# A change to a kernel

A Trainium2 kernel in raw Bass. Each change is traced through the code before it is run; then its result is given, and at the end why.

## The inputs

From the reference program:

~~~python
D_MODEL = 1024
BATCH = 1
SEQ = 512
DEPTH = 2
NSA_HEADS = 8
NSA_KV_HEADS = 2
NSA_GROUP = NSA_HEADS // NSA_KV_HEADS
HEAD_DIM = 64
ROPE_DIMS = HEAD_DIM // 4
ROPE_THETA = 500000.0
CMP_BLOCK = 32
CMP_STRIDE = 16
CMP_HIDDEN = 2 * HEAD_DIM
SLC_BLOCK = 64
SLC_TOPK = 16
WINDOW = 512
Q_BLOCK = 128
SLC_Q_CHUNK = 32
NSA_WIDTH = NSA_HEADS * HEAD_DIM
KV_WIDTH = NSA_KV_HEADS * HEAD_DIM
S5_WIDTH = 256
S5_GROUP_CH = 16
S5_GROUPS = S5_WIDTH // S5_GROUP_CH
S5_STATE = 64
N_BRANCHES = 2
N_EXPERT_GROUPS = 4
EXPERTS_PER_GROUP = 8
N_EXPERTS = N_EXPERT_GROUPS * EXPERTS_PER_GROUP
EXPERT_TOP_K = 2
EXPERT_FF = 512
MOE_BLOCK = 128
RMS_EPS = 1e-6
NEG_BIG = -1e30
IN_COLS = NSA_WIDTH + 6 * KV_WIDTH + 3 * NSA_HEADS + S5_WIDTH + N_BRANCHES * D_MODEL
kernel_name = 'hybrid_nsa_s5_hiermoe_trunk'
~~~

The reference program's inputs, by name, type and shape:

~~~text
x: float32 [1, 512, 1024]
positions: int32 [1, 512]
norm_mix: float32 [2, 1024]
norm_ffn: float32 [2, 1024]
w_in: float32 [2, 1024, 3608]
q_gain: float32 [2, 64]
k_gain: float32 [2, 64]
cmp_k_pos: float32 [2, 32, 64]
cmp_k_w1: float32 [2, 2048, 128]
cmp_k_w2: float32 [2, 128, 64]
cmp_v_pos: float32 [2, 32, 64]
cmp_v_w1: float32 [2, 2048, 128]
cmp_v_w2: float32 [2, 128, 64]
s5_a_re: float32 [2, 16, 64]
s5_a_im: float32 [2, 16, 64]
s5_log_dt: float32 [2, 16]
s5_b_re: float32 [2, 16, 64, 16]
s5_b_im: float32 [2, 16, 64, 16]
s5_c_re: float32 [2, 16, 16, 64]
s5_c_im: float32 [2, 16, 16, 64]
s5_d: float32 [2, 256]
s5_glu: float32 [2, 256, 512]
proj_nsa: float32 [2, 512, 1024]
proj_s5: float32 [2, 256, 1024]
w_out: float32 [2, 1024, 1024]
router_group: float32 [2, 1024, 4]
router_group_bias: float32 [2, 4]
router_expert: float32 [2, 1024, 32]
router_expert_bias: float32 [2, 32]
expert_gate: float32 [2, 32, 1024, 512]
expert_up: float32 [2, 32, 1024, 512]
expert_down: float32 [2, 32, 512, 1024]
~~~

## The kernel

This version passes the check below. Parts that the changes do not touch are left out, as marked.

~~~python
from contextlib import ExitStack
import itertools
import numpy as np
import concourse.bass as bass
from concourse import mybir
F32 = mybir.dt.float32
I32 = mybir.dt.int32
BF16 = mybir.dt.bfloat16
ALU = mybir.AluOpType
ACT = mybir.ActivationFunctionType
AX = mybir.AxisListType
P = 128
D = 1024
S = 512
NT = S // P
KD = D // P
# ... lines 17 to 30 left out
NE = 32
FF = 512
KF = FF // P
CAP = 64
NROOT = 16
PAIRS = NE // 2
# ... lines 37 to 44 left out
PI_2 = float(np.float32(np.float64(int((TWO_PI - PI_1) * 2 ** 21)) / 2 ** 21))
PI_3 = float(np.float32(TWO_PI - PI_1 - PI_2))
PI_MAX = 3.1415925
ROUND = 12582912.0
GATES = [0, 1, 2, 3, 8, 9, 10, 11, 12, 13, 14, 15, 4, 5, 6, 7]
CHUNKS = ([("w_in", C_Q, KD, CW), ("w_in", C_Q + CW, KD, CW), ("w_in", C_KS, KD, CW), ("w_in", C_U, KD, CW),
           ("w_in", C_KC, KD, CW)]
# ... lines 52 to 58 stand in the diff
RING_AT = [0, 1, 2] + [3, 3] + [3, 2] + [0, 2] * (FAST // 2) + [1, 0, 2]
def chunk_before(c):
    if c == C_FAST + FAST:
# ... lines 62 to 115 left out
def trunk(nc, a, out):
    with ExitStack() as ctx:
        def sb(name, shape, dt=F32):
            return ctx.enter_context(nc.sbuf_tensor(name, shape, dt))
        sems = {"mix": [], "exp": []}
        def sem(name, part="mix"):
            s = ctx.enter_context(nc.semaphore(name))
            if part:
                sems[part].append(s)
            return s
# ... lines 126 to 132 left out
        arena = sb("arena", [P, 130 * KB])
        decay = sb("decay", [P, NST])
        def view(at_kb, *shape):
            n = int(np.prod(shape))
            v = arena[:, int(at_kb * KB):int(at_kb * KB) + n]
            names = "abcd"[:len(shape)]
            if len(shape) == 1:
                return v
            return v.rearrange(f"p ({' '.join(names)}) -> p {' '.join(names)}", **dict(zip(names, shape)))
# ... lines 142 to 158 left out
        xg = view(96, KD, 2 * CAP)
        xrow = view(100, D + NROOT)
# ... lines 161 to 211 left out
        w_o = view(64, 2, KD, 512)
        xT = view(96, 2, KD, P)
        rt = view(104.25, 8, NE)
# ... lines 215 to 222 stand in the diff
        before_h = sb("before_h", [P, P], BF16)
        ones_h = sb("ones_h", [P, P], BF16)
        member = sb("member", [P, NT, NE], BF16)
        iota_i = h[:, 3, 0:P].bitcast(I32)
        iota_f = sb("iota_f", [P, P])
        row_f = sb("row_f", [P, NT, 2])
# ... lines 229 to 244 left out
        g_ffn = sb("g_ffn", [P, KD])
# ... lines 246 to 263 left out
        rscale = sb("rscale", [P, 2, GRP])
        rs = sb("rs", [P, 12, NT])
        place = sb("place", [P, 9, NT, 2])
# ... lines 267 to 272 stand in the diff
        halves = sb("halves", [P, 2, NT])
        slot_root = halves[:, 0, 0:1]
        MAXR = S // CAP
        x_rows = nc.dram_tensor("x_rows", (S, D + NROOT), F32, kind="Internal").ap()
        y_rows = nc.dram_tensor("y_rows", (2 * S, D), F32, kind="Internal").ap()
        cnt = sb("cnt", [P, 13])
        rounds = sb("rounds", [P, 2], I32)
        bank = ctx.enter_context(nc.psum_tensor("bank", [P, 8, 512], F32))
# ... lines 281 to 288 left out
        exp_clear = sem("exp_clear", None)
        pe_left = sem("pe_left", None)
        x_tile = [sem(f"x_tile{t}", None) for t in range(NT)]
        exp_chain = sem("exp_chain", "exp")
# ... lines 293 to 350 left out
        w_o_in = [sem(f"w_o_in{i}") for i in range(2)]
        route_in = sem("route_in")
        route_w = sem("route_w")
# ... lines 354 to 361 stand in the diff
        shares_copied = sem("shares_copied", "exp")
        y_blank = sem("y_blank", "exp")
        y_near = sem("y_near", "exp")
        diag_ready = sem("diag_ready", "exp")
# ... lines 366 to 368 left out
        rounds_ready = sem("rounds_ready", "exp")
        slot_in = [sem(f"slot_in{i}", "exp") for i in range(NSLOT)]
        gate_free = sem("gate_free", "exp")
        up_free = sem("up_free", "exp")
        down_free = sem("down_free", "exp")
        x_out = sem("x_out", "exp")
        slot_copied = sem("slot_copied", "exp")
        row_copied = sem("row_copied", "exp")
        yslot_free = sem("yslot_free", "exp")
        rows_in = sem("rows_in", "exp")
        xt_done = sem("xt_done", "exp")
        xg_ready = sem("xg_ready", "exp")
        silu_done = sem("silu_done", "exp")
        act_ready = sem("act_ready", "exp")
        at_done = sem("at_done", "exp")
        at_ready = sem("at_ready", "exp")
        y_ready = sem("y_ready", "exp")
        y_out = sem("y_out", "exp")
        half_done = sem("half_done", "exp")
        comb_step = sem("comb_step", "exp")
        y_tok = [sem(f"y_tok{i}", "exp") for i in range(NT)]
# ... lines 390 to 393 left out
        EMPTY = 4096
# ... lines 395 to 435 left out
            def do(self, ins):
                self(ins)
                self.sync()
        def wait_reg(eng, s, value):
            eng.wait_ge(s, value)
            eng.sem_inc(tick, 1)
        def leave(eng, s):
            eng.drain().then_inc(s, 1)
        def enter(eng, s, l):
            wait_reg(eng, s, l + 1)
# ... lines 446 to 456 left out
        def _(pool):
# ... lines 458 to 490 left out
            pool.sem_inc(mix_clear, 1)
            pool.sem_inc(exp_clear, 1)
            with pool.Fori(0, DEPTH) as l:
# ... lines 494 to 547 left out
                def gather(idx):
                    pool.indirect_dma_start(xrow, None, x_rows[:, :], bass.IndirectOffsetOnAxis(ap=idx, axis=0),
                                            bounds_check=S - 1, oob_is_err=False).then_inc(rows_in, 16)
                def scatter(idx):
                    pool.indirect_dma_start(y_rows[:, :], bass.IndirectOffsetOnAxis(ap=idx, axis=0), yslot, None,
# ... lines 553 to 559 stand in the diff
                for s in sems["mix"]:
                    pool.sem_clear(s)
                pool.sem_inc(mix_clear, 1)
                pool.wait_ge(y_blank, 32)
                pool.wait_ge(rounds_ready, 1)
                earlier = pool.value_load(rounds[0:1, 1:2], min_val=0, max_val=PAIRS * (MAXR - 1))
                with pool.Fori(0, earlier + (PAIRS - 2)) as it:
                    wait_reg(pool, xg_ready, it * 3 + 7)
                    pool.tensor_copy(slot_tok[:, :], table[:, 1, bass.ds(it + 2, 1)]).then_inc(slot_copied, 1)
                    wait_reg(pool, slot_copied, it + 1)
                    gather(slot_tok[:, :])
                    wait_reg(pool, y_ready, it * 2 + 4)
                    pool.tensor_copy(slot_row[:, :], table[:, 0, bass.ds(it, 1)]).then_inc(row_copied, 1)
                    wait_reg(pool, row_copied, it + 1)
                    scatter(slot_row[:, :])
                    wait_reg(pool, y_out, it * 16 + 16)
                    pool.sem_inc(yslot_free, 1)
                wait_reg(pool, y_ready, earlier * 2 + 2 * (PAIRS - 2) + 4)
                pool.tensor_copy(slot_row[:, :], table[:, 0, bass.ds(earlier + (PAIRS - 2), 1)]).then_inc(row_copied, 1)
                wait_reg(pool, row_copied, earlier + (PAIRS - 1))
# ... lines 580 to 586 stand in the diff
                    pool.sem_clear(s)
                pool.sem_inc(exp_clear, 1)
        @block.sync
        def _(sp):
            sp.dma_start(x[:, 0, :], a["x"][0][0:P, :]).then_inc(x_tile[0], 16)
            with sp.Fori(0, DEPTH) as l:
                def small(s, dst, src):
                    sp.dma_start(dst, src, allow_slow_non_contiguous=True).then_inc(s, 16)
                def weights(c):
                    name, col, k, n = CHUNKS[c]
                    if chunk_before(c) is not None:
                        sp.wait_ge(*last_use(chunk_before(c)))
                    dst = ring[RING_AT[c]].rearrange("p (k n) -> p k n", k=k)
                    if name == "proj_nsa":
                        src = lay(name, l)[:, col:col + n].rearrange("(j g d) n -> j d g n", j=KVH, g=GRP)
                        for j in range(KVH):
                            for g in range(GRP):
                                sp.dma_start(dst[DH * j:DH * j + DH, g, :], src[j, :, g, :]).then_inc(ring_in[RING_AT[c]], 16)
                    else:
                        src = lay(name, l)[:, col:col + n].rearrange("(k p) n -> p k n", p=P)
                        sp.dma_start(dst, src).then_inc(ring_in[RING_AT[c]], 16)
                enter(sp, mix_clear, l)
# ... lines 609 to 612 left out
                wait_reg(sp, pe_left, l + 1)
                sp.dma_start(w_last, lay("w_in", l)[:, C_KS + CW:C_KS + 2 * CW + 24].rearrange("(k p) n -> p k n", p=P))\
# ... lines 615 to 635 left out
                small(route_in, g_ffn[:, :], lay("norm_ffn", l).rearrange("(p k) -> p k", p=P))
# ... lines 637 to 642 left out
                enter(sp, exp_clear, l)
                rows = y_rows.rearrange("(s k) d -> s k d", k=2)
                for k in range(2):
                    sp.dma_start(rows[:, k, :], a["x"][0]).then_inc(y_blank, 16)
                for c in range(5, len(CHUNKS)):
                    weights(c)
                def load(i, pair, last=False):
                    w = a["expert_" + KINDS[i % 6 // 2]]
                    if by_halves(i % LOADS, last):
                        n = KD * FF // 2
                        src = w[bass.ds(l * NE + 2 * pair, 2), :, :].rearrange("o (p k) n -> p o (k n)", p=P)
                        d = sp.dma_start(half_of(i).rearrange("p e k n -> p e (k n)"), src[:, :, n * (i % 2):n * (i % 2) + n])
                    else:
                        src = w[bass.ds(l * NE + 2 * pair + i % 2, 1), :, :]
                        d = sp.dma_start(slot_of(i), src.rearrange("o (p k) n -> p (o k) n", p=P))
# ... lines 658 to 660 left out
                sp.wait_ge(o_evac, 8)
                for c in range(2):
                    cols = slice(512 * c, 512 * c + 512)
                    sp.dma_start(w_o[:, c], lay("w_out", l)[:, cols].rearrange("(k p) n -> p k n", p=P))\
                      .then_inc(w_o_in[c], 16)
                sp.wait_ge(sT_ready, 2)
                sp.wait_ge(half_sum, len(HALF_SUMS))
                for i in range(2):
                    load(i, 0)
                sp.wait_ge(merged, KD)
                for i in range(2, 7):
                    load(i, i // 6)
                sp.wait_ge(out_mm, 2 * NT - 1)
# ... lines 674 to 682 stand in the diff
                earlier = sp.value_load(rounds[0:1, 1:2], min_val=0, max_val=PAIRS * (MAXR - 1))
                def refill(j, base, pair, last=False):
                    i = j % LOADS
                    prev = last_load(i) if j >= LOADS else j - NSLOT
                    if KINDS[prev % 6 // 2] == "down":
                        wait_reg(sp, down_free, base + (prev // 6 + 1))
                    else:
                        done = prev % 2 + 1 if by_halves(prev, last) else 2
                        wait_reg(sp, freed(prev), base * 2 + (prev // 6 * 2 + done))
                    load(i, pair, last)
                with sp.Fori(0, nb * (PAIRS // BODY) - 1) as q:
                    for j in range(NSLOT, LOADS + NSLOT):
                        refill(j, q * BODY, (q * BODY + j // 6) % PAIRS)
                for j in range(NSLOT, LOADS):
                    refill(j, earlier + (PAIRS - BODY), PAIRS - BODY + j // 6, True)
                wait_reg(sp, up_free, earlier * 2 + 2 * (PAIRS - 1))
                wait_reg(sp, y_out, earlier * 16 + 16 * (PAIRS - 1))
                for t in range(NT):
                    sp.dma_start(ytok[t], y_rows[2 * P * t:2 * P * t + 2 * P, :].rearrange("(p k) d -> p k d", k=2))\
                      .then_inc(y_tok[t], 16)
                wait_reg(sp, gate_free, earlier * 2 + 2 * PAIRS)
                leave(sp, left_exp)
            for t in range(NT):
                sp.wait_ge(x_tile[t], 16 * (DEPTH + 1))
                sp.dma_start(out[0][P * t:P * t + P, :], x[:, t, :]).then_inc(out_sem, 16)
            sp.wait_ge(out_sem, 16 * NT)
        N_S5_IN = 16 * (2 + 2 + 2 + 2 + 1)
        @block.tensor
        def _(pe):
# ... lines 712 to 714 left out
            def turn(t):
                pe.wait_ge(norm["mix", "h"], t + 1)
                for q in range(2):
# ... lines 718 to 720 left out
                    for k in range(4):
                        m = pe.transpose(bank[:, 4 + i % 4, P * k:P * k + P],
                                         h[:, t, P * (4 * q + k):P * (4 * q + k) + P], ident[:, :])
# ... lines 724 to 977 left out
            def turn_x(t, c):
# ... lines 979 to 981 left out
                for k in range(4):
                    r = pe.transpose(bank[:, 4 + c, P * k:P * k + P], x[:, t, 512 * c + P * k:512 * c + P * k + P], ident[:, :])
                r.then_inc(xt_turned, 1)
            def logits(t, c):
                pe.wait_ge(xt_copied, 2 * t + c + 1)
                if c == 0:
                    pe.wait_ge(route_w, 1)
                    if t >= 2:
                        pe.wait_ge(slots_ready, 4 * (t - 1))
# ... lines 991 to 1002 left out
                        r = pe.matmul(bank[:, 6 + t % 2, 96:96 + NE], ones_h[:, :], member[:, i, :],
                                      start=(i == 0), stop=(i == NT - 1))
                r.then_inc(prefix_mm, 1)
# ... lines 1006 to 1017 stand in the diff
                    out_part(t, 0, 0, 2)
                    if t:
                        turn_x(t - 1, 0)
# ... lines 1021 to 1035 left out
                    else:
                        out_part(t, 1, 3, KD)
                    if t:
                        tabulate(t - 1)
# ... lines 1040 to 1050 stand in the diff
                        r = pe.transpose(bank[:, k // 4, P * (k % 4):P * (k % 4) + P],
                                         xrow[:, k:D:KD], ident[:, :])
                        if k % 4 == 3:
                            r.then_inc(xt_done, 1)
                def keep_turning(n):
                    for i in range(n):
                        pe.matmul(bank[:, i % 2, 0:CW], ident[:, :], w_r.rearrange("p k n -> p (k n)")[:, 0:CW], start=True, stop=True)
                def both(dst, moving, first, cols, n, half=None, second_half=None):
                    for k in range(n) if half is None else range(n // 2 * half, n // 2 * half + n // 2):
                        if k == n // 2 and second_half is not None:
                            wait_reg(pe, xg_ready, second_half)
# ... lines 1062 to 1066 left out
                def pair(pp, base, last):
                    it = base + pp
# ... lines 1069 to 1072 left out
                    def matrix(dst, first, free, second_half=None):
                        if by_halves(first, last):
                            for half in range(2):
                                landed(first + half)
                                both(dst, xg, first, slice(0, FF), KD, half, second_half).then_inc(free, 1)
                        else:
                            landed(first, first + 1)
                            both(dst, xg, first, slice(0, FF), KD, None, second_half).then_inc(free, 2)
                    wait_reg(pe, xg_ready, it * 3 + 2)
                    matrix(bank[:, 2, :], 6 * pp, gate_free, it * 3 + 4)
                    matrix(bank[:, 3, :], 6 * pp + 2, up_free)
                    if last:
                        pe.wait_ge(shares_ready, 1)
                        for t in range(NT):
                            r = pe.transpose(bank[:, 7, P * t:P * t + P], share[:, t, :], ident[:, :])
# ... lines 1088 to 1094 stand in the diff
                        r = pe.transpose(bank[:, 6, P * f:P * f + P], hid[:, f:FF:KF], ident[:, :])
                    r.then_inc(at_done, 1)
                    if last:
                        keep_turning(3)
                    wait_reg(pe, at_ready, it + 1)
                    for rows in range(2) if last else (None,):
                        landed(*((6 * pp + 4, 6 * pp + 5) if rows is None else (6 * pp + 4 + rows,)))
                        for half in range(2):
                            if rows != 1:
                                wait_reg(pe, y_ready, it * 2 + (1 + half))
                            r = both(bank[:, 4 + half, :], actT, 6 * pp + 4, slice(512 * half, 512 * half + 512), KF, rows)
# ... lines 1106 to 1116 stand in the diff
                for pp in range(BODY):
                    pair(pp, earlier + (PAIRS - BODY), pp == BODY - 1)
                pe.wait_ge(shares_copied, 1)
                for t, half in NEAR:
                    by_products = l == DEPTH - 1 and t == NT - 1
                    if t == 0:
                        wait_reg(pe, y_ready, earlier * 2 + (2 * PAIRS + 1 + half))
# ... lines 1124 to 1132 left out
                    if l + 1 < DEPTH and (t, half) == NEAR[-2]:
                        enter(pe, mix_clear, l + 1)
# ... lines 1135 to 1137 left out
            for i in range(4):
                pe.matmul(bank[:, 3, :], ident[:, :], bbw.rearrange("p i t c -> p (i t c)"), start=True, stop=True)
            pe.wait_ge(pool_const, N_POOL)
            pe.wait_ge(dve_const, N_DVE_CONST)
            pe.sem_inc(pe_left, 1)
            for l in range(DEPTH):
                filled[:] = [0, 0]
                if l == 0:
                    enter(pe, mix_clear, l)
# ... lines 1147 to 1189 left out
                    if n + 1 < len(UNITS):
                        scores(n + 1)
                    values(n)
# ... lines 1193 to 1201 stand in the diff
        @block.scalar
        def _(act):
            def square(l, t):
# ... lines 1205 to 1216 left out
            def ffn_norm(t):
                ffn_square(t, 0)
                for c in range(2 if t < NT - 1 else 1):
# ... lines 1220 to 1222 left out
                    act.activation(xT[:, t % 2, 4 * c:4 * c + 4, :].rearrange("p k t -> p (k t)"), bank[:, 4 + c, :], ACT.Copy)\
# ... lines 1224 to 1226 left out
                act.dma_start(x_rows[P * t:P * t + P, 0:D], x[:, t, :]).then_inc(x_out, 16)
# ... lines 1228 to 1230 left out
                act.dma_start(x_rows[P * t:P * t + P, D:D + NROOT], row_root[:, t, :]).then_inc(x_out, 16)
            def evac(g):
# ... lines 1233 to 1236 left out
                if kind == "u":
                    for j in range(4):
                        for i in range(S5L):
                            r = act.activation(us5[CH * (S5L - 1 - i):CH * (S5L - i), 4 * g[1] + j, :],
                                               b[CH * j:CH * j + CH, i:S:S5L], ACT.Copy)
                elif kind in ("kc", "vc"):
                    o = 1 if kind == "vc" else 0
                    for hh in range(KVH):
                        rows = slice(DH * hh, DH * hh + DH)
                        for e in range(2):
                            r = act.activation(k2[DH * e:DH * e + DH, o, hh, :], b[rows, e:S:2], ACT.Copy)
                elif kind == "tok":
                    if g[1] == 5:
                        act.activation(gsig[:, g[2], :], b[:, CW:CW + 24], ACT.Copy).then_inc(ng_copied, 1)
                    r = act.activation(raw[:, g[2], CW * (g[1] - 2):CW * (g[1] - 1)], b[:, 0:CW], ACT.Copy)
                elif kind == "hid":
                    r = act.activation(ghid[:, :], b[:, 0:P], ACT.Gelu_apprx_tanh)
                elif kind == "th":
                    r = act.activation(gcmp.rearrange("p c n -> p (c n)"), b[:, 0:P], ACT.Copy)
                elif kind == "cmp":
                    if g[1] == 0:
                        r = act.activation(kcraw[0:NCMP, :], b[0:NCMP, 0:P], ACT.Copy)
# ... lines 1259 to 1310 left out
            def exp(n, i):
# ... lines 1312 to 1322 left out
            def evac_prob(n, kt):
# ... lines 1324 to 1328 left out
                act.activation(pT[:, c % 4, 0:w], bank[:, 4, 0:w], ACT.Copy).then_inc(evac_act, 1)
# ... lines 1330 to 1344 left out
            for l in range(DEPTH):
# ... lines 1346 to 1399 left out
                for i in range(4):
                    exp(0, i)
                for n in range(len(UNITS)):
# ... lines 1403 to 1405 left out
                    for i in range(4):
                        if n + 1 < len(UNITS):
                            exp(n + 1, i)
# ... lines 1409 to 1411 left out
                        evac_heads(n)
                for step in range(2 * len(UNITS), 2 * len(UNITS) + 4):
                    evac_fills(step)
# ... lines 1415 to 1425 stand in the diff
                act.sem_inc(yslot_free, 1)
                with act.Fori(0, nb * PAIRS) as it:
                    wait_reg(act, gate_free, it * 2 + 2)
                    act.activation(hid, bank[:, 2, :], ACT.Silu, scale=slot_root).then_inc(silu_done, 1)
                    wait_reg(act, at_done, it + 1)
                    act.activation(actT.rearrange("p a b -> p (a b)"), bank[:, 6, :], ACT.Copy).then_inc(at_ready, 1)
                    wait_reg(act, half_done, it + 1)
                    wait_reg(act, yslot_free, it + 1)
                    act.activation(yslot[:, 0:512], bank[:, 4, :], ACT.Copy).then_inc(y_ready, 1)
                    wait_reg(act, down_free, it + 1)
                    act.activation(yslot[:, 512:1024], bank[:, 5, :], ACT.Copy).then_inc(y_ready, 1)
                leave(act, left_exp)
        @block.vector
        def _(dve):
            TT, TS, STT = dve.tensor_tensor, dve.tensor_scalar, dve.scalar_tensor_tensor
            def bc(ap, n):
                shape = list(ap.shape)
                return ap.unsqueeze(len(shape)).broadcast_to(shape + [n])
# ... lines 1444 to 1446 left out
            def reduce_angle(link, src, k, sin_in, cos_in, last):
                link.do(TS(k, src, 1.0 / TWO_PI, ROUND, ALU.mult, ALU.add))
                link.do(TS(k, k, ROUND, None, ALU.subtract))
                link.do(STT(sin_in, k, -PI_1, src, ALU.mult, ALU.add))
                link.do(STT(sin_in, k, -PI_2, sin_in, ALU.mult, ALU.add))
                link.do(STT(sin_in, k, -PI_3, sin_in, ALU.mult, ALU.add))
                link.do(TS(cos_in, sin_in, np.pi / 2, None, ALU.add))
                link.do(TS(k, cos_in, float(np.pi), TWO_PI, ALU.is_gt, ALU.mult))
# ... lines 1455 to 1460 left out
            for i in range(HALF):
                m = dve.memset(invf[:, i:i + 1], float(inv[i]))
            m.then_inc(dve_const, 1)
            for i in range(NE):
                m = dve.memset(desc[:, i:i + 1], float(NE - i))
            m.then_inc(dve_const, 1)
            for i in range(8):
                m = dve.memset(thr[:, i:i + 1], float(CAP * (i + 1)))
# ... lines 1469 to 1472 left out
            def angles():
# ... lines 1474 to 1478 left out
                link0.do(TT(ang, bc(posf, HALF), mid(invf[:, :], 5), ALU.mult))
# ... lines 1480 to 1488 left out
            def copy_turned(t):
                if t == 0:
                    dve.wait_ge(gain_in, 16)
                for i in range(2 * t, 2 * t + 2):
                    q = i % 2
                    dve.wait_ge(norm["mix", "tr"], i + 1)
                    TT(hT[:, 4 * q:4 * q + 4, P * t:P * t + P], bank[:, 4 + i % 4, :].rearrange("p (k t) -> p k t", k=4),
                       bc(g_mix[:, 4 * q:4 * q + 4], P), ALU.mult).then_inc(norm["mix", "hT"], 1)
            for l in range(DEPTH):
# ... lines 1498 to 1570 left out
                dve.sem_inc(lb_ready, 1)
# ... lines 1572 to 1605 left out
                def norm_qk(t):
# ... lines 1607 to 1618 left out
                    dve.sem_inc(qk_ready, 1)
# ... lines 1620 to 1742 left out
                dve.sem_inc(kcn_ready, 1)
                dve.wait_ge(gsig_ready, 1)
                do(TS(gsig, gsig, 1.0, 0.5, ALU.add, ALU.mult))
                def gate_s5():
                    dve.wait_ge(fill_evac, FIDX[("z", 3)] + 1)
                    for m in range(2):
                        STT(sT[:, m, :], zsig[:, m, :], 1.0, zval[:, m, :], ALU.add, ALU.mult).then_inc(sT_ready, 1)
# ... lines 1750 to 1762 left out
                def weigh(n):
# ... lines 1764 to 1772 left out
                    if br == CMPB:
                        pr = prob[:, n % 2, 0, 0:P].rearrange("p (i c) -> p i c", i=4)
                        TT(pr, pr, bc(s, NCMP + 1), ALU.mult).then_inc(p_ready, 4)
# ... lines 1776 to 1796 left out
                for m in range(KD):
# ... lines 1798 to 1801 left out
                    link(STT(gates[:, m, :], gates[:, m, :], 1.0, bank[:, o, :], ALU.add, ALU.mult))
                    do(STT(gates[:, 8 + m, :], gates[:, 8 + m, :], 1.0, bank[:, o + 1, :], ALU.add, ALU.mult))
                    TT(mergedT[:, m, :], gates[:, m, :], gates[:, 8 + m, :], ALU.add).then_inc(merged, 1)
                V = lambda i: rs[:, i, :]
                FIRST, RANK, ROUND_, PAIR, B_, A_, H64, T0_, T1_ = range(9)
                def mix_in_x(t, c):
                    dve.wait_ge(out_mm, 2 * t + c + 1)
                    xv = x[:, t, 512 * c:512 * c + 512]
                    STT(xv, bank[:, c, :], 0.5, xv, ALU.mult, ALU.add).then_inc(x_mixed, 1)
                def rstd(t):
# ... lines 1812 to 1815 left out
                    dve.reciprocal(row_root[:, t, :], stat[:, 2, t:t + 1].broadcast_to([P, NROOT])).then_inc(norm["ffn", "rstd"], 1)
                    dve.wait_ge(norm["ffn", "rstd"], t + 1)
                def choose(t):
# ... lines 1819 to 1821 left out
                    do(STT(L, bank[:, 6 + t % 2, 0:NR], row_root[:, t, 0:1], b_r[:, :], ALU.mult, ALU.add))
                    def first_max(src, n, top, first):
                        do(dve.tensor_reduce(top, src, AX.X, ALU.max))
                        do(STT(rt[:, 4, 0:n], src, top, desc[:, 0:n], ALU.is_equal, ALU.mult))
                        do(dve.tensor_reduce(first, rt[:, 4, 0:n], AX.X, ALU.max))
                    first_max(L[:, 0:4], 4, rs[:, 0, t:t + 1], rs[:, 1, t:t + 1])
                    do(TS(rt[:, 0, 0:4], desc[:, 0:4], rs[:, 1, t:t + 1], 1.0, ALU.is_equal, ALU.subtract))
                    do(STT(g4(rt[:, 1, :]), bc(rt[:, 0, 0:4], 8), BIG, g4(L[:, 4:NR]), ALU.mult, ALU.add))
                    tops, first = rt[:, 6, 0:8], [place[:, FIRST, t, k:k + 1] for k in range(2)]
                    do(dve.max(tops, rt[:, 1, :]))
                    for k in range(2):
                        n = link(STT(rt[:, 4 + k, :], rt[:, 1, :], tops[:, k:k + 1], desc[:, :], ALU.is_equal, ALU.mult))
# ... lines 1834 to 1836 left out
                    n = link(STT(rt[:, 5, :], desc[:, :], first[0], rt[:, 5, :], ALU.not_equal, ALU.mult))
                    link(TS(rt[:, 2, :], desc[:, :], first[0], None, ALU.is_equal))
                    link.sync(n)
                    do(dve.tensor_reduce(first[1], rt[:, 5, :], AX.X, ALU.max))
                    do(TS(rt[:, 3, :], desc[:, :], first[1], None, ALU.is_equal))
                    TT(member[:, t, :], rt[:, 2, :], rt[:, 3, :], ALU.add).then_inc(member_ready, 1)
                def assign(t):
# ... lines 1844 to 1851 stand in the diff
                    pair = link(TS(pl(PAIR), pl(T0_), ROUND, None, ALU.subtract))
                    link.sync(n)
                    rank = link(dve.tensor_reduce(pl(RANK), rt[:, 4:6, :], AX.X, ALU.add))
                    link.sync(pair)
                    n = link(STT(pl(T0_), pl(PAIR), 2.0, pl(FIRST), ALU.mult, ALU.add))
                    link.sync(rank)
                    rank = link(TS(pl(T1_), pl(RANK), -(CAP - 1) / 2, 1.0 / CAP, ALU.add, ALU.mult))
                    link.sync(n)
                    n = link(TS(pl(H64), pl(T0_), -float(CAP), float(CAP * NE), ALU.mult, ALU.add))
                    link.sync(rank)
                    rank = link(TS(pl(T1_), pl(T1_), ROUND, None, ALU.add))
                    link.sync(n)
                    n = link(TT(pl(H64), pl(H64), pl(RANK), ALU.add))
                    link.sync(rank)
# ... lines 1866 to 1876 stand in the diff
                dve.sem_inc(route_w, 1)
                for t in range(NT):
                    if t:
                        rstd(t - 1)
                        choose(t - 1)
# ... lines 1882 to 1887 stand in the diff
                rstd(NT - 1)
# ... lines 1889 to 1905 stand in the diff
                dve.sem_inc(r_exp_in, 1)
                do(TT(V(6), V(3), V(2), ALU.subtract))
                dve.sem_inc(r_exp_in, 1)
# ... lines 1909 to 1916 left out
                do(STT(w_near[:, :, :], place[:, A_, :, :], cnt[:, 12:13], wk, ALU.is_equal, ALU.mult))
                do(TT(w_far[:, :, :], wk, w_near[:, :, :], ALU.subtract))
                leave(dve, left_mix)
                dve.wait_ge(rounds_ready, 1)
# ... lines 1921 to 1934 stand in the diff
                    STT(hid, bank[:, 3, :], slot_root, hid, ALU.mult, ALU.mult).then_inc(act_ready, 1)
                with dve.Fori(0, earlier + (PAIRS - 1)) as it:
                    gated(it)
                    for q in range(2):
                        wait_reg(dve, xt_done, it * 2 + (q + 3))
                        gain_rows(q)
                        if q == 0:
                            wait_reg(dve, act_ready, it + 1)
                            root_rows()
                late = Chain(dve, exp_chain)
                wait_reg(dve, down_free, earlier + (PAIRS - 1))
                for t in range(NT):
                    for k, dst in enumerate((share, share_b)):
                        late(TS(dst[:, t, :], iota_f[:, :], place[:, B_, t, k:k + 1], w_near[:, t, k:k + 1],
                                ALU.is_equal, ALU.mult))
                late.sync()
                late.do(TT(share, share, share_b, ALU.add))
                dve.sem_inc(shares_ready, 1)
                gated(earlier + (PAIRS - 1))
                dve.wait_ge(shares_turned, 1)
                dve.tensor_copy(shareT.rearrange("p t c -> p (t c)"), bank[:, 7, :]).then_inc(shares_copied, 1)
                def add_far(t, *ks):
                    for k in ks or range(2):
# ... lines 1958 to 1961 left out
                        STT(x[:, t, :], ytok[t][:, k, :], w_far[:, t, k:k + 1], x[:, t, :], ALU.mult, ALU.add)\
# ... lines 1963 to 1969 left out
                if l + 1 < DEPTH:
# ... lines 1971 to 1974 left out
                    enter(dve, mix_clear, l + 1)
# ... lines 1976 to 1990 left out
                else:
                    for k in range(2):
                        TS(diag[:, k, :], ident[:, :], w_far[:, NT - 1, k:k + 1], None, ALU.mult).then_inc(diag_ready, 1)
# ... lines 1994 to 2021 left out
~~~

## The check

Each version is built for the chip and then run in the instruction-level simulator with its race detector on. The run must end, and the outputs must be finite and agree with the reference within bounds. A version can fail by a data race, a semaphore race, a deadlock, NaN or inf, wrong values, a read of memory that it has not written, or a refusal by the build. The simulator fills memory that was never written with NaN and refuses most reads of bytes that still belong to an earlier tile.

## Change 1, to the kernel above

~~~diff
--- before.py
+++ after.py
@@ -52,7 +52,6 @@
           + [("w_in", C_GA + CW * (g // 2), KD, CW) for g in GATES[::2]]
           + [("proj_s5", 0, 2, D), ("proj_nsa", 0, 4, 512), ("proj_nsa", 512, 4, 512)])
 NRING = 4
-KEEP = (4, 3, 6)
 PLAIN = 2
 FAST = 8 - PLAIN
 C_FAST = 5 + PLAIN
@@ -215,8 +214,9 @@
         lg = view(105.25, NT, NR)
         row_root = view(106, NT, NROOT)
         junk = view(112, 512)
-        slot_hot = view(107, 2, 2, P)
-        pair_hot = view(109, 2, 2, P)
+        slot_hot = view(107, 2, P)
+        pair_hot = view(108, 2, P)
+        row_hot = view(109, NT, P)
         ident = sb("ident", [P, P])
         causal = h[:, 0, 0:P]
         before = h[:, 2, 0:P]
@@ -267,6 +267,7 @@
         w_far = sb("w_far", [P, NT, 2])
         w_near = sb("w_near", [P, NT, 2])
         table = sb("table", [P, 2, P], I32)
+        first_slot = sb("first_slot", [P, NT, 2])
         slot_tok = sb("slot_tok", [P, 1], I32)
         slot_row = sb("slot_row", [P, 1], I32)
         g_route = sb("g_route", [P, KD])
@@ -354,8 +355,12 @@
         xt_turned = sem("xt_turned")
         xt_copied = sem("xt_copied")
         member_ready = sem("member_ready")
-        slots_ready = sem("slots_ready")
-        table_mm = sem("table_mm")
+        slots_ready = sem("slots_ready", "exp")
+        table_mm = sem("table_mm", "exp")
+        hot_ready = sem("hot_ready", "exp")
+        rows_mm = sem("rows_mm", "exp")
+        roots_mm = sem("roots_mm", "exp")
+        rows_copied = sem("rows_copied", "exp")
         table_ready = sem("table_ready", "exp")
         shares_ready = sem("shares_ready", "exp")
         shares_turned = sem("shares_turned", "exp")
@@ -553,7 +558,6 @@
                                             bounds_check=2 * S - 1, oob_is_err=False).then_inc(y_out, 16)
                 pool.wait_ge(table_ready, 1)
                 pool.wait_ge(x_out, 32 * NT)
-                gather(table[:, 1, 0:1])
                 pool.wait_ge(xg_ready, 4)
                 gather(table[:, 1, 1:2])
                 wait_reg(pool, left_mix, l * 4 + 4)
@@ -580,7 +584,7 @@
                 scatter(slot_row[:, :])
                 wait_reg(pool, y_out, earlier * 16 + 16 * (PAIRS - 1))
                 pool.sem_inc(yslot_free, 1)
-                wait_reg(pool, rows_in, earlier * 16 + 16 * PAIRS)
+                wait_reg(pool, rows_in, earlier * 16 + 16 * (PAIRS - 1))
                 pool.dma_reset()
                 wait_reg(pool, left_exp, l * 4 + 4)
                 for s in sems["exp"]:
@@ -674,9 +678,7 @@
                 load(7, 1)
                 sp.wait_ge(out_mm, 2 * NT)
                 leave(sp, left_mix)
-                sp.wait_ge(x_out, 32 * NT)
                 load(8, 1)
-                sp.wait_ge(rows_in, 16)
                 load(9, 1)
                 sp.wait_ge(rounds_ready, 1)
                 nb = sp.value_load(rounds[0:1, 0:1], min_val=1, max_val=MAXR)
@@ -1006,12 +1008,29 @@
             def tabulate(t):
                 for k in range(2):
                     pe.wait_ge(slots_ready, 4 * t + 2 * k + 2)
-                    r = pe.matmul(bank[:, 2, 0:P], slot_hot[:, t % 2, k, :], pair_hot[:, t % 2, k, :],
+                    r = pe.matmul(bank[:, 3, 0:P], slot_hot[:, k, :], pair_hot[:, k, :],
                                   start=(t == 0 and k == 0), stop=(t == NT - 1 and k == 1))
                 r.then_inc(table_mm, 1)
-            def keep_at_work(n):
-                for i in range(n):
-                    pe.matmul(bank[:, 3, :], ident[:, :], x[:, i % NT, 0:512], start=True, stop=True)
+            def first_rows(c, *tiles):
+                for t in tiles:
+                    pe.wait_ge(hot_ready, t + 1)
+                    r = pe.matmul(bank[:, c, :], row_hot[:, t, :],
+                                  x[:, t, :].rearrange("q (p k) -> q k p", k=KD)[:, 4 * c:4 * c + 4, :],
+                                  start=(t == 0), stop=(t == NT - 1))
+                    if t == NT - 1:
+                        r.then_inc(rows_mm, 1)
+            def first_roots(*tiles):
+                for t in tiles:
+                    r = pe.matmul(bank[:, 6, P:P + 1], row_hot[:, t, :], row_root[:, t, 0:1],
+                                  start=(t == 0), stop=(t == NT - 1))
+                    if t == NT - 1:
+                        r.then_inc(roots_mm, 1)
+            def turn_first(c):
+                pe.wait_ge(rows_copied, c + 1)
+                for k in range(4):
+                    o = 512 * c + P * k
+                    r = pe.transpose(bank[:, c, P * k:P * k + P], xrow[:, o:o + P], ident[:, :])
+                r.then_inc(xt_done, 1)
             def project_out_and_route():
                 pe.wait_ge(merged, KD - 1)
                 for t in range(NT):
@@ -1040,11 +1059,14 @@
                 t = NT - 1
                 turn_x(t, 1)
                 logits(t, 1)
-                keep_at_work(KEEP[0])
+                first_rows(0, 0, 1, 2)
+                first_rows(1, 0)
                 prefix(t)
-                keep_at_work(KEEP[1])
-                tabulate(t)
-                keep_at_work(KEEP[2])
+                first_rows(1, 1, 2)
+                first_roots(0, 1, 2)
+                first_rows(0, t)
+                first_rows(1, t)
+                first_roots(t)
             def experts(l):
                 def turn_rows():
                     for k in range(KD):
@@ -1088,7 +1110,7 @@
                         r.then_inc(shares_turned, 1)
                         keep_turning(1)
                     else:
-                        wait_reg(pe, rows_in, it * 16 + 32)
+                        wait_reg(pe, rows_in, it * 16 + 16)
                         turn_rows()
                     wait_reg(pe, act_ready, it + 1)
                     for f in range(KF):
@@ -1106,11 +1128,12 @@
                             if half == 0 and rows != 0:
                                 r.then_inc(half_done, 1)
                     r.then_inc(down_free, 1)
-                pe.wait_ge(rows_in, 16)
-                turn_rows()
                 pe.wait_ge(rounds_ready, 1)
                 nb = pe.value_load(rounds[0:1, 0:1], min_val=1, max_val=MAXR)
                 earlier = pe.value_load(rounds[0:1, 1:2], min_val=0, max_val=PAIRS * (MAXR - 1))
+                turn_first(0)
+                tabulate(NT - 1)
+                turn_first(1)
                 with pe.Fori(0, nb * (PAIRS // BODY) - 1) as q:
                     for pp in range(BODY):
                         pair(pp, q * BODY, False)
@@ -1193,9 +1216,9 @@
                 fill(2 * KD * len(FILL))
                 pe.wait_ge(sT_ready, 2)
                 merge()
+                enter(pe, exp_clear, l)
                 project_out_and_route()
                 leave(pe, left_mix)
-                enter(pe, exp_clear, l)
                 experts(l)
                 leave(pe, left_exp)
                 pe.sem_inc(pe_left, 1)
@@ -1415,11 +1438,15 @@
                 enter(act, exp_clear, l)
                 for t in range(NT):
                     ffn_norm(t)
+                for c in range(2):
+                    act.wait_ge(rows_mm, c + 1)
+                    act.activation(xrow[:, 512 * c:512 * c + 512], bank[:, c, :], ACT.Copy).then_inc(rows_copied, 1)
                 act.wait_ge(r_exp_in, 1)
                 act.activation(rs[:, 8:12, :].rearrange("p g t -> p t g"), lg[:, :, 0:4], ACT.Exp).then_inc(r_exp, 1)
                 act.wait_ge(r_exp_in, 2)
                 act.activation(rs[:, 7, :], rs[:, 6, :], ACT.Exp).then_inc(r_exp, 1)
                 leave(act, left_mix)
+                act.wait_ge(x_out, 32 * NT)
                 act.wait_ge(rounds_ready, 1)
                 nb = act.value_load(rounds[0:1, 0:1], min_val=1, max_val=MAXR)
                 act.sem_inc(y_ready, 2)
@@ -1844,8 +1871,6 @@
                     pl = lambda i: place[:, i, t, :]
                     do(TS(pl(T0_), pl(FIRST), -0.5, (NE - 0.5) / 2, ALU.mult, ALU.add))
                     do(TS(pl(T0_), pl(T0_), ROUND, None, ALU.add))
-                    if t >= 2:
-                        dve.wait_ge(table_mm, t - 1)
                     dve.wait_ge(prefix_mm, t + 1)
                     for k in range(2):
                         n = link(TT(rt[:, 4 + k, :], rt[:, 2 + k, :], bank[:, 6 + t % 2, 64:64 + NE], ALU.mult))
@@ -1866,11 +1891,21 @@
                     do(TS(pl(ROUND_), pl(T1_), ROUND, None, ALU.subtract))
                     link(STT(pl(B_), pl(ROUND_), -float(CAP), pl(H64), ALU.mult, ALU.add))
                     do(STT(pl(A_), pl(ROUND_), float(PAIRS), pl(PAIR), ALU.mult, ALU.add))
+                    do(STT(first_slot[:, t, :], pl(A_), float(P), pl(B_), ALU.mult, ALU.add))
+                    do(TS(row_hot[:, t, :], iota_f[:, :], first_slot[:, t, 0:1], None, ALU.is_equal))
+                    STT(row_hot[:, t, :], iota_f[:, :], first_slot[:, t, 1:2], row_hot[:, t, :], ALU.is_equal, ALU.add)\
+                        .then_inc(hot_ready, 1)
+                def one_hots(t):
+                    if t:
+                        dve.wait_ge(table_mm, t)
                     for k in range(2):
-                        TS(slot_hot[:, t % 2, k, :], iota_f[:, :], place[:, B_, t, k:k + 1], None, ALU.is_equal)\
+                        TS(slot_hot[:, k, :], iota_f[:, :], place[:, B_, t, k:k + 1], None, ALU.is_equal)\
                             .then_inc(slots_ready, 1)
-                        TS(pair_hot[:, t % 2, k, :], iota_f[:, :], place[:, A_, t, k:k + 1], row_f[:, t, k:k + 1],
+                        TS(pair_hot[:, k, :], iota_f[:, :], place[:, A_, t, k:k + 1], row_f[:, t, k:k + 1],
                            ALU.is_equal, ALU.mult).then_inc(slots_ready, 1)
+                def gain_rows(q):
+                    TT(xg[:, 4 * q:4 * q + 4, :], bank[:, q, :].rearrange("p (k c) -> p k c", k=4),
+                       bc(g_ffn[:, 4 * q:4 * q + 4], P), ALU.mult).then_inc(xg_ready, 1)
                 enter(dve, exp_clear, l)
                 dve.wait_ge(route_in, N_ROUTE_IN)
                 do(TT(w_r[:, :, :], w_r[:, :, :], bc(g_route[:, :], NR), ALU.mult))
@@ -1882,6 +1917,7 @@
                     mix_in_x(t, 0)
                     if t:
                         assign(t - 1)
+                        one_hots(t - 1)
                     mix_in_x(t, 1)
                 dve.wait_ge(xt_turned, 2 * NT)
                 dve.tensor_copy(xT[:, (NT - 1) % 2, 4:8, :].rearrange("p k t -> p (k t)"), bank[:, 5, :]).then_inc(xt_copied, 1)
@@ -1889,17 +1925,24 @@
                 choose(NT - 1)
                 assign(NT - 1)
                 do(dve.tensor_reduce(cnt[:, 8:9], bank[:, 6 + (NT - 1) % 2, 96:96 + NE], AX.X, ALU.max))
-                dve.wait_ge(table_mm, NT)
-                do(TS(table[:, 0, :].rearrange("p (h w v) -> p h w v", h=4, w=4),
-                      bank[:, 2, 0:P].rearrange("p (h v w) -> p h w v", h=4, w=4), float(EMPTY), None, ALU.add))
-                TS(table[:, 1, :], table[:, 0, :], 1, None, ALU.logical_shift_right).then_inc(table_ready, 1)
                 do(TS(cnt[:, 0:8], thr[:, :], cnt[:, 8:9], None, ALU.is_lt))
                 do(dve.tensor_reduce(cnt[:, 9:10], cnt[:, 0:8], AX.X, ALU.add))
                 link(TS(cnt[:, 10:11], cnt[:, 9:10], 1.0, None, ALU.add))
+                do(TS(cnt[:, 11:12], cnt[:, 9:10], float(PAIRS), None, ALU.mult))
+                dve.tensor_copy(rounds[:, :], cnt[:, 10:12]).then_inc(rounds_ready, 1)
+                one_hots(NT - 1)
+                dve.wait_ge(roots_mm, 1)
+                dve.tensor_copy(slot_root, bank[:, 6, P:P + 1]).then_inc(xg_ready, 1)
+                dve.wait_ge(xt_done, 1)
+                gain_rows(0)
+                dve.wait_ge(table_mm, NT)
+                do(TS(table[:, 0, :].rearrange("p (h w v) -> p h w v", h=4, w=4),
+                      bank[:, 3, 0:P].rearrange("p (h v w) -> p h w v", h=4, w=4), float(EMPTY), None, ALU.add))
+                dve.wait_ge(xt_done, 2)
+                dve.sem_inc(xg_ready, 1)
+                gain_rows(1)
+                TS(table[:, 1, :], table[:, 0, :], 1, None, ALU.logical_shift_right).then_inc(table_ready, 1)
                 link(TS(cnt[:, 12:13], cnt[:, 9:10], float(PAIRS), float(PAIRS - 1), ALU.mult, ALU.add))
-                do(TS(cnt[:, 11:12], cnt[:, 9:10], float(PAIRS), None, ALU.mult))
-                dve.sem_inc(xg_ready, 1)
-                dve.tensor_copy(rounds[:, :], cnt[:, 10:12]).then_inc(rounds_ready, 1)
                 for t in range(NT):
                     link(TS(lg[:, t, 0:4], lg[:, t, 0:4], rs[:, 0, t:t + 1], None, ALU.subtract))
                 link.sync()
@@ -1921,14 +1964,6 @@
                 earlier = dve.value_load(rounds[0:1, 1:2], min_val=0, max_val=PAIRS * (MAXR - 1))
                 def root_rows():
                     dve.tensor_copy(slot_root, xrow[:, D:D + 1]).then_inc(xg_ready, 1)
-                def gain_rows(q):
-                    TT(xg[:, 4 * q:4 * q + 4, :], bank[:, q, :].rearrange("p (k c) -> p k c", k=4),
-                       bc(g_ffn[:, 4 * q:4 * q + 4], P), ALU.mult).then_inc(xg_ready, 1)
-                for q in range(2):
-                    dve.wait_ge(xt_done, q + 1)
-                    gain_rows(q)
-                    if q == 0:
-                        root_rows()
                 def gated(it):
                     wait_reg(dve, silu_done, it + 1)
                     wait_reg(dve, up_free, it * 2 + 2)
~~~

### Trace

1. The diff, hunk by hunk.
- `KEEP` goes.
- `slot_hot` and `pair_hot` shrink to `[2, P]` at 107 and 108. `row_hot` `[NT, P]` appears at 109.
- `first_slot` is a new SBUF tensor of 8 floats per partition.
- `slots_ready` and `table_mm` move to the "exp" set. `hot_ready`, `rows_mm`, `roots_mm` and `rows_copied` are added there.
- Pool: the gather for pair 0 goes, and the final `rows_in` total drops by 16.
- SP: load 8 loses its `x_out` wait and load 9 its `rows_in` wait.
- PE: `tabulate` moves to bank 3, `keep_at_work` goes, and `first_rows` (banks 0, 1), `first_roots` (bank 6, column 128) and `turn_first` come. The last `tabulate` moves into `experts`, and `rows_in` becomes `it * 16 + 16`. `enter(pe, exp_clear, l)` moves ahead of routing.
- ACT: two copies into `xrow`, and a wait on `x_out`.
- DVE: `one_hots` is split out of `assign`, `row_hot` is built, and the first `gain_rows` and the table are reordered before `left_mix`.

2. Arena layout. Taking KB as 256 floats, `slot_hot` is 107 to 108, `pair_hot` 108 to 109, `row_hot` (512 floats) 109 to 111, and `junk` 112 to 114. `row_root` ends at 106.25. None overlap. `xrow` is 100 to 104.0625 and `xg` 96 to 100. `xT` is 96 to 104, so it lies under both.

3. Does ACT write `xrow` while PE still reads `xT`? ACT waits `rows_mm` of c+1, which is posted by the t=3 matmul issued after `logits(t, 1)`. By the Trainium skill's TensorE page, matmuls finish in program order. Closed. `gain_rows(0)` writes `xg` after `xt_done` 1, later still.

4. Slot arithmetic. `first_slot` = 128·A + B. A is 16·round + pair, and B is 64·(expert − 2·pair) + rank − 64·round, between 0 and 127. Equality with iota 0..127 therefore holds only for A = 0. A token with both experts in pair 0 gets two ones through `ALU.is_equal, ALU.add`. The `do` on the A line completes B as well, and each following step is a `do` but the last, which posts `hot_ready`. The values are right.

5. Layout of the rows. The moving operand is `"q (p k) -> q k p"`, sliced to four k: steps 1 (count 4) and 8 (count 128), 512 columns, one bank, partitions from dim 0. It gives `bank[slot, 128k + p] = x[tok, 8p + k]`. `turn_first` transposes blocks of 128, giving the same operand as the old `xrow[:, k:D:KD]`. Empty slots become zero and their root becomes zero, so all stays finite. The output is 2-D against a 3-D moving operand; the element counts agree, and the Trainium skill gives no rule against it.

6. Banks 0 and 1. Is DVE still reading them for `mix_in_x(3, c)` when `first_rows` starts? `turn_x(3, 1)` needs the mixed x of tile 3, but its wait lines are left out. In any case its result is copied under `xt_turned` 2·NT, and DVE issues that copy after `mix_in_x(3, 1)`. `logits(3, 1)` waits `xt_copied` 8, and `first_rows` follows it. Closed from printed lines, and x is final then too. The groups in banks 0, 1, 6 and 7 interleave in separate banks, so no `start` clears another's bits.

7. Bank 6. `first_roots(0, 1, 2)` starts after `prefix(3)` and after `hot_ready` 3, which `assign(2)` posts after its reads of bank 6. Tile 3 uses bank 7. `row_root` of each tile precedes its `hot_ready`. DVE reads column 128 after `roots_mm` 1. The next write to bank 6 waits for `act_ready`. Closed.

8. Bank 3. `tabulate(0)` waits `slots_ready` 4, after DVE is through the merge. The up matrix overwrites bank 3 in pair 0. Could that precede DVE's read of the table? The gate matrix first waits `xg_ready` 4 at its second half. That is `gain_rows(1)`, issued after `do(TS(table[:, 0, ...` has completed. Closed.

9. One-hot buffers are now single. `one_hots(t)` waits `table_mm` t, and PE posts the t-th in iteration t for tile t−1. DVE iteration 3 runs `one_hots(2)`, needing `table_mm` 2 from `tabulate(1)`, PE iteration 2. The final `one_hots(3)` needs 3, from PE iteration 3. `logits(t)` needs `slots_ready` 4(t−1), from DVE iteration t−1. No cycle.

10. The tail as a chain. `assign(3)` gives `hot_ready` 4, then `rows_mm` and `rows_copied`. `rounds_ready` comes before `one_hots(3)`. PE does `turn_first(0)`, `tabulate(3)`, `turn_first(1)`; DVE waits roots, `xt_done` 1, `table_mm` 4, `xt_done` 2. ACT copies the rows before it waits `r_exp_in`, so DVE's late posting of that does not block it. No deadlock.

11. `xg_ready` counts. Root copy 1, `gain_rows(0)` 2, `sem_inc` 3, `gain_rows(1)` 4. Can the sequencer `sem_inc` overtake `gain_rows(0)`? The intervening `do` waits for a later instruction of the strict-FIFO VectorE queue. Closed. The waits 2, 4 and `it * 3 + 7` still fit.

12. `rows_in`: pair 1 posts 16, the loop `earlier + PAIRS - 2` more, total 16·(earlier + PAIRS − 1), as waited. PE at it=0 waits 16, at it=1 waits 32. The gather for pair 1 overwrites `xrow` after `xg_ready` 4, hence after `xt_done` 2. `gather` still waits for `x_out` and `table_ready`.

13. Semaphore sets. PE now enters `exp_clear` before its first wait on `slots_ready`, and DVE and ACT enter before their use. Pool clears the set after all `left_exp`. `tabulate(3)` after PE's `left_mix` touches only exp semaphores. Closed.

14. ACT's early work. `hid`, `actT` and `yslot` may share 104 to 112; their views are left out. The DMA that reads `row_root` is closed by `act.wait_ge(x_out, 32 * NT)`. DVE's uses of `lg` end before `r_exp_in` 1, which ACT takes before any Silu. PE reads of the one-hots precede the gate matmuls. `slot_root` aliases `halves`; `rstd(3)` is past by then.

15. Removed SP waits. Load 7 follows `out_mm` 7 and load 8 `out_mm` 8, which suits the halves of `w_o` at 64 and 80. Does load 8 or 9 land on `junk` or `row_hot`? The slot views are left out. Load 8 formerly never waited for DVE's last routing work, so its slot cannot hold `rt`. Load 9 formerly had the table's completion behind it. A 16 KB slot ending at the arena's 130 starts at 114, exactly where `junk` ends; that fits but is not shown. This stays open.

16. Weighing. Values, banks, counts and semaphore sets close. The riskiest printed access is the up matrix over bank 3, closed by `xg_ready` 4 behind the `do` on `table`. The unresolved risk is the unguarded load 8 or 9, which would be a data race if its slot covers routing scratch. The forecast is a pass.

Verdict before the run: it passes the check (chance of passing: 69 in 100).

### Result

The version passed the check. It also gave the right result on a Trainium2 chip.

## Why change 1 passed

A near version failed with a data race:

~~~text
RaceCondition: Single-core race (core 0)
WRITE(arena) without proper synchronization with prior op READ(arena) that updates x_out to 32, but this WRITE only waited on x_out >= 0. The prior op is SDMA packets on HWDGE queue of Activation (qActDynamicHW) engines 0,1,2,3,4,5,6,7,8,9,10,11,12,13,14,15 (#6 on engine 0).
Prior Instruction I-9112 : ACT DMACopy wait:S[ffn_rstd]>=1 out=[dt.float32@x_rows_set+1024:[[1040, 128], [1, 16]]] in=[dt.float32@arena_set+27136:[[33280, 128], [1, 16]]] queue=qActDynamicHW mode=Copy oob_is_err=True cce_op=AluOpType.bypass single_packet=False ant_dge_precooked=True  update:S[x_out]+=16
[cut]
~~~

From that version to this one:

~~~diff
--- before.py
+++ after.py
@@ -1447,4 +1447,5 @@
                 act.activation(rs[:, 7, :], rs[:, 6, :], ACT.Exp).then_inc(r_exp, 1)
                 leave(act, left_mix)
+                act.wait_ge(x_out, 32 * NT)
                 act.wait_ge(rounds_ready, 1)
                 nb = act.value_load(rounds[0:1, 0:1], min_val=1, max_val=MAXR)
~~~

Before the change, pair 0 needed `pe.wait_ge(rows_in, 16)`. The gather that posted it ran only after `pool.wait_ge(x_out, 32 * NT)`, so every expert write behind PE also came after the row DMAs. The change drops pair 0's gather and that PE wait. PE now gets the first rows through `rows_copied`, `xt_done` and `xg_ready`, none of which follows `x_out`.

ACT's added `act.wait_ge(x_out, 32 * NT)` restores the order. Each tile posts 16 + 16, so the wait is for 128. ACT's Silu, `actT` and `yslot` writes follow it, and DVE's first write in `gated` waits on `silu_done`.

The near version lacks only that line. Its message names a read at arena offset 27136 = 106 · 256, the start of `row_root`, by tile 0's second DMA (`x_out` to 32). The writer is cut off. It is likely an ACT write after `leave(act, left_mix)`, or one ordered behind it, since the wait on ACT cures it.

The deciding rule comes from the message: the write needs a wait on the DMA's semaphore. The DMA page of the Trainium skill agrees that only the full count tells that a DMA is done. The passing version was also right on the chip; no chip run of the near version is shown.

The trace in hindsight. Step 14 decided it: it names the DMA that reads `row_root` and closes it with `act.wait_ge(x_out, 32 * NT)`. Step 14 leaves the places of `hid`, `actT` and `yslot` open because their views are left out, and its claim that DVE's uses of `lg` have ended rests partly on left-out lines. Step 15 leaves loads 8 and 9 open for the same reason. The simulator pass shows no race there in that run. Step 16 ranks the bank 3 overwrite as riskiest, while the near version's race was in the access that step 14 closed.

To carry over. When a gather or a wait is removed because its data now comes another way, list what else its semaphore chain ordered, such as outgoing DMAs that still read scratch which later writes reuse, and find the wait on the full count that now stands before the first such write.
